# A change to a kernel

A Trainium2 kernel in Tile. Each change is traced through the code before it is run; then its result is given, and at the end why.

## The inputs

From the reference program:

~~~python
D_MODEL = 1024
BATCH = 1
SEQ = 512
DEPTH = 2
EPS = 1e-6
D_FF = 4 * D_MODEL
CONV_CH = D_MODEL // 2
CONV_WIDTH = 31
ATTN_HEAD_DIM = 64
ATTN_HEADS = (D_MODEL // 2) // ATTN_HEAD_DIM
ATTN_WIDTH = ATTN_HEADS * ATTN_HEAD_DIM
MOBA_BLOCK = 256
MOBA_TOP_K = 3
MOBA_Q_CHUNK = 32
AB_IN_WIDTH = 2 * CONV_CH + 3 * ATTN_WIDTH
AB_OUT_WIDTH = CONV_CH + ATTN_WIDTH
LRU_WIDTH = D_MODEL
LRU_HEADS = 8
LRU_BLOCK = LRU_WIDTH // LRU_HEADS
LRU_CONV_WIDTH = 4
LRU_C = 8.0
N_EVEN = (DEPTH + 1) // 2
N_ODD = DEPTH // 2
CHUNK = 64
N_META = 16
ROPE_THETA = 10000.0
A_HEADS = 4
A_DK = 128
A_DV = 128
A_CONV = 4
B_HEADS = 4
B_DH = 128
IDX_HEADS = 8
IDX_DIM = 64
TOPK_MAX = 256
TOPK_DIV = 4
Q_BLOCK = 64
D_FF_2 = 2816
FFN_CONV = 3
A_WIDTH = A_HEADS * A_DV
B_WIDTH = B_HEADS * B_DH
IN_SPLITS = (A_HEADS * A_DK, A_HEADS * A_DK, A_WIDTH, A_WIDTH, A_HEADS, A_HEADS,
             B_WIDTH, B_DH, B_DH, IDX_HEADS * IDX_DIM, IDX_DIM, IDX_HEADS)
IN_COLS = sum(IN_SPLITS)
def setup_inputs(seed=0):
    out = dict(first_inputs(seed))
    for name, value in second_inputs(seed + 1).items():
        if name != "x":
            out[name + "_2"] = value
    return out
def setup_inputs(seed=0):
    import zlib
    import numpy as np
    out = dict(_drawn_inputs(seed))
    spreads = {}
    factors = {'ab_ln_g': 3.021,
     'ab_ln_b': 5.101,
     'c_b_r': 8.0,
     'c_b_i': 8.0,
     'a_out_norm_2': 5.944,
     'q_norm_2': 8.0,
     'k_norm_2': 8.0,
     'kidx_norm_2': 5.868,
     'norm_ffn_2': 2.877}
    for name, (base, spread) in spreads.items():
        noise = np.random.default_rng([zlib.crc32(name.encode()), seed]).standard_normal(out[name].shape)
        drawn = base * np.exp(spread * noise) if base else spread * noise
        out[name] = __import__('jax').numpy.asarray(drawn.astype(out[name].dtype))
    for name, factor in factors.items():
        out[name] = (out[name] * factor).astype(out[name].dtype)
    return out
~~~

## The kernel

This version passes the check below. Parts that the changes do not touch are left out, as marked.

~~~python
import math
from contextlib import ExitStack
import numpy as np
import concourse.bass as bass
import concourse.tile as tile
from concourse import mybir
F32 = mybir.dt.float32
F32R = mybir.dt.float32r
I32 = mybir.dt.int32
AF = mybir.ActivationFunctionType
ALU = mybir.AluOpType
AX = mybir.AxisListType
PSUM = bass.MemoryType.PSUM
P = 128
D = 1024
KB = D // P
S = 512
META = 16
T2 = S + META
EPS = 1e-6
NEG = -1.0e30
SQ2PI = math.sqrt(2.0 / math.pi)
class K:
    def __init__(self, ctx, tc, a):
        self.tc, self.nc, self.a = tc, tc.nc, a
        self.V, self.S, self.G, self.PE = tc.nc.vector, tc.nc.scalar, tc.nc.gpsimd, tc.nc.tensor
        self.cp = ctx.enter_context(tc.tile_pool(name="const", bufs=1))
        self.xp = ctx.enter_context(tc.tile_pool(name="xp", bufs=1))
        self.sp = ctx.enter_context(tc.tile_pool(name="sp", bufs=2))
        self.wp = ctx.enter_context(tc.tile_pool(name="wp", bufs=2))
        self.lo = tc.nc.vector
        self.pending = None
        self.n = 0
    def name(self, s):
        self.n += 1
        return f"{s}_{self.n}"
    def t(self, pool, shape, tag, dt=F32, bufs=None):
        kw = {} if bufs is None else {"bufs": bufs}
        return pool.tile(shape, dt, name=self.name(tag), tag=tag, **kw)
    def setup(self):
        nc, cp = self.nc, self.cp
        self.ident = cp.tile([P, P], F32, name="ident")
        nc.sync.dma_start(self.ident, self.a["c_ident"])
        self.ones = cp.tile([P, P], F32, name="ones")
        self.G.memset(self.ones, 1.0)
    def load_vectors(self, groups):
        nc = self.nc
        self.vec = {}
        for gi, rows in enumerate(groups):
# ... lines 50 to 57 left out
            c = self.cp.tile([P, P], F32, name=f"vcols{gi}")
            self.S.copy(c[:, :n], ps[:, :n])
            for name, ap, cnt in rows:
                self.vec[name] = (c, self.vec[name][1])
    def col(self, name, i):
        c, n = self.vec[name]
        return c[:, n + i:n + i + 1]
    def cols(self, name, i, n):
        c, o = self.vec[name]
        return c[:, o + i:o + i + n]
    def aux(self, tag="a"):
        return self.t(self.pp, [P, 512], tag, bufs=2)
    def weight(self, ap, kb, cols, lo_engine=None):
        raw = self.t(self.wp, [P, KB * P], "wraw", bufs=3)
        hi = self.t(self.wp, [P, KB * P], "whi", F32R)
        lo = self.t(self.wp, [P, KB * P], "wlo", F32R)
        n = kb * cols
        self.nc.sync.dma_start(raw[:, :n].rearrange("p (k c) -> p k c", k=kb),
                               ap.rearrange("(k p) c -> p k c", p=P))
        self.S.copy(hi[:, :n], raw[:, :n])
        (lo_engine or self.lo).tensor_tensor(lo[:, :n], raw[:, :n], hi[:, :n].bitcast(F32), op=ALU.subtract)
        r = lambda x: x[:, :n].rearrange("p (k c) -> p k c", k=kb)
        return r(hi), r(lo)
    def mm(self, T):
        if T == S:
            if self.wide:
                ps = self.t(self.pp, [P, 2, 512], "mm", bufs=2)[:, 0, :]
            else:
                ps = self.t(self.pp, [P, 512], "mm", bufs=2)
            return ps, [(ps, 0, S)], ps
        ps = self.t(self.pp, [P, 2, 512], "mm", bufs=2)
        h = T2 // 2
        return ps[:, :, :h], [(ps[:, 0, :h], 0, h), (ps[:, 1, :h], h, T2)], ps
    def v3(self, x, T):
        return x if T == S else x.rearrange("p (a t) -> p a t", a=2)
    def dense(self, w, parts, T, evac, first=0, order=None):
        kb = len(parts)
        for b in range(w.shape[1] // P):
            view, halves, ps = self.mm(T)
            n = 0
            for k0 in range(0, kb, KB):
                k1 = min(kb, k0 + KB)
                wh, wl = self.weight(w[P * k0:P * k1, P * b:P * b + P], k1 - k0, P)
                for k in order or range(k0, k1):
                    xh, xl = parts[k]
                    for wt, xt in ((wh, xh), (wh, xl), (wl, xh)):
                        for o, t0, t1 in halves:
                            self.PE.matmul(o, lhsT=wt[:, k - k0, :], rhs=xt[:, t0:t1],
                                           start=n == 0, stop=n == 3 * kb - 1)
                        n += 1
            self.flush()
            evac(first + b, view)
    def flush(self):
        if self.pending:
            f, self.pending = self.pending, None
            f()
    def split(self, x, hi, lo, lo_engine=None, hi_engine=None):
        if hi_engine is self.V:
            self.V.tensor_copy(hi, x)
        else:
            self.S.copy(hi, x)
        (lo_engine or self.V).tensor_tensor(lo, x, hi.bitcast(F32), op=ALU.subtract)
    def norm_begin(self, T):
        self.xparts = [(self.t(self.xp, [P, T2], f"xh{k}", F32R)[:, :T],
                        self.t(self.xp, [P, T2], f"xl{k}", F32R)[:, :T]) for k in range(KB)]
        self.sacc = self.t(self.xp, [P, T2], "sacc")[:, :T]
    def norm_block(self, kb, gain, T):
        x = self.x[kb][:, T2 - T:]
        hi, lo = self.xparts[kb]
        self.S.activation(hi, x, AF.Copy, scale=gain)
        self.V.scalar_tensor_tensor(lo, x, gain, hi.bitcast(F32), op0=ALU.mult, op1=ALU.subtract)
        if kb == 0:
            self.S.activation(self.sacc, x, AF.Square)
        else:
            sq = self.t(self.sp, [P, T2], "sq")[:, :T]
            self.S.activation(sq, x, AF.Square)
            (self.V if kb == KB - 1 else self.G).tensor_tensor(self.sacc, self.sacc, sq, op=ALU.add)
    def rsqrt(self, x, shape, tag):
        V = self.V
        y = self.t(self.sp, shape, tag + "y")
        u = self.t(self.sp, shape, tag + "u")
        yi, xi = y.bitcast(I32), x.bitcast(I32)
        V.tensor_scalar(yi, xi, 1, None, op0=ALU.logical_shift_right)
        V.tensor_scalar(yi, yi, -1.0, float(0x5f3759df), op0=ALU.mult, op1=ALU.add)
        for _ in range(3):
            V.tensor_tensor(u, y, y, op=ALU.mult)
            V.scalar_tensor_tensor(u, u, -0.5, x, op0=ALU.mult, op1=ALU.mult)
            V.scalar_tensor_tensor(y, u, 1.5, y, op0=ALU.add, op1=ALU.mult)
        return y
    def tok_tiles(self, T):
        off = T - S
        r = [(i, off + P * i, P) for i in range(S // P)]
        return r + ([(4, 0, META)] if off else [])
    def col_sums(self, acc, T, scale, bias):
        ps = self.aux()
        for i, t0, n in self.tok_tiles(T):
            self.PE.matmul(ps[:n, i:i + 1], lhsT=acc[:, t0:t0 + n], rhs=self.ones[:, 0:1], start=True, stop=True)
        c = self.t(self.sp, [P, 5], "csum")
        if T != S:
            self.G.memset(c, 1.0)
            self.V.tensor_scalar(c[:META, 4:5], ps[:META, 4:5], scale, bias, op0=ALU.mult, op1=ALU.add)
        self.V.tensor_scalar(c[:, :4], ps[:, :4], scale, bias, op0=ALU.mult, op1=ALU.add)
        return c if T != S else c[:, :4]
    def spread(self, r, T, tag):
        dg = self.t(self.sp, [P, 4, P], "diag", bufs=1)
        self.V.tensor_tensor(dg, self.ident[:, None, :].to_broadcast([P, 4, P]),
                             r[:, :4, None].to_broadcast([P, 4, P]), op=ALU.mult)
        ps = self.aux()
        self.PE.matmul(ps, lhsT=self.ones, rhs=dg.rearrange("p a b -> p (a b)"), start=True, stop=True)
        bc = self.t(self.xp, [P, T2], tag)[:, :T]
        self.S.copy(bc[:, T - S:], ps)
        if T != S:
            dm = self.t(self.sp, [META, META], "diagm", bufs=1)
            self.V.tensor_scalar(dm, self.ident[:META, :META], r[:META, 4:5], None, op0=ALU.mult)
            pm = self.aux()
            self.PE.matmul(pm[:, :META], lhsT=self.ones[:META, :], rhs=dm, start=True, stop=True)
            self.S.copy(bc[:, :META], pm[:, :META])
        return bc
    def norm_end(self, T):
        c = self.col_sums(self.sacc, T, 1.0 / D, EPS)
        self.rT = self.rsqrt(c, list(c.shape), "rn")
        self.rbc = self.spread(self.rT, T, "rbc")
    def load_x(self, nxt):
        nc = self.nc
        self.x = [self.t(self.xp, [P, T2], f"x{k}") for k in range(KB)]
        nxt.begin()
        with self.tc.tile_pool(name="xin", bufs=1) as xi:
            xin = [self.t(xi, [P, D], f"xin{i}") for i in range(4)]
            for i in range(4):
                nc.sync.dma_start(xin[i], self.a["x"][0, P * i:P * i + P, :])
            for k in range(KB):
                ps = self.aux()
                for i in range(4):
                    self.PE.transpose(ps[:, P * i:P * i + P], xin[i][:, P * k:P * k + P], self.ident)
                self.V.tensor_copy(self.x[k][:, META:], ps)
                nxt.block(k)
        nxt.end()
    def residual(self, nb, ps, T, half=False):
        x = self.x[nb][:, T2 - T:]
        self.V.scalar_tensor_tensor(self.v3(x, T), ps, 0.5 if half else 1.0, self.v3(x, T), op0=ALU.mult, op1=ALU.add)
    def mixer_ab(self, nxt):
        a, V, S_, G, PE = self.a, self.V, self.S, self.G, self.PE
        w_in, w_out = a["ab_w_in"][0], a["ab_w_out"][0]
        with ExitStack() as es:
            mp = es.enter_context(self.tc.tile_pool(name="ab", bufs=1))
            wk = es.enter_context(self.tc.tile_pool(name="abw", bufs=2))
# ... lines 204 to 213 left out
            def ev_val(b, ps):
                V.tensor_tensor(val[b], ps, self.rbc, op=ALU.mult)
            def ev_gate(b, ps):
                g = self.t(wk, [P, S], "gate")
                V.tensor_tensor(g, ps, self.rbc, op=ALU.mult)
                S_.activation(g, g, AF.Tanh, scale=0.5)
                G.memset(z[b][:, :30], 0.0)
                V.scalar_tensor_tensor(z[b][:, 30:], g, 1.0, val[b], op0=ALU.add, op1=ALU.mult)
            def conv(b):
                cacc[b] = self.t(mp, [P, S], f"val{b}")
                for j in range(31):
                    w = cw[:, j * 4 + b:j * 4 + b + 1]
                    if j == 0:
                        V.tensor_scalar(cacc[b], z[b][:, 0:S], w, None, op0=ALU.mult)
                    else:
                        V.scalar_tensor_tensor(cacc[b], z[b][:, j:j + S], w, cacc[b], op0=ALU.mult, op1=ALU.add)
# ... lines 230 to 235 left out
            def ev_qk(b, ps):
                V.tensor_tensor(qk[b], ps, self.rbc, op=ALU.mult)
            def ev_v(b, ps):
                t = self.t(wk, [P, S], "gate")
                V.tensor_tensor(t, ps, self.rbc, op=ALU.mult)
                pt = self.aux("b")
                for i in range(4):
                    PE.transpose(pt[:, P * i:P * i + P], t[:, P * i:P * i + P], self.ident)
                for i in range(4):
                    S_.copy(vt[i][:, P * b:P * b + P], pt[:, P * i:P * i + P])
            def scores(p, i):
                W = P * (i + 1)
# ... lines 248 to 263 left out
            def values(p, i, s, m):
                W = P * (i + 1)
# ... lines 266 to 323 left out
            def ev(nb, ps):
                self.residual(nb, ps, S)
                nxt.block(nb)
            self.dense(w_out, yp, S, ev, order=[4, 5, 6, 7, 0, 1, 2, 3])
            nxt.end()
    def mlp1(self, l, nxt):
        a, V, S_, G = self.a, self.V, self.S, self.G
        w_up, w_down = a["w_up"][l], a["w_down"][l]
        with ExitStack() as es:
            hp = es.enter_context(self.tc.tile_pool(name="hid", bufs=1))
            wk = es.enter_context(self.tc.tile_pool(name="hidw", bufs=2))
# ... lines 335 to 339 left out
                def up(b, ps):
                    t = self.t(wk, [P, S], "relu")
                    S_.activation(t, ps, AF.Relu)
                    V.tensor_tensor(t, t, t, op=ALU.mult)
                    self.split(t, *hid[b], hi_engine=V)
# ... lines 345 to 349 left out
                def down(nb, ps):
                    t = self.t(wk, [P, S], "down")
                    V.tensor_tensor(t, ps, r2, op=ALU.mult)
                    V.tensor_tensor(self.x[nb][:, META:], self.x[nb][:, META:], t, op=ALU.add)
                    if half:
                        nxt.block(nb)
                self.dense(w_down[2048 * half:2048 * half + 2048, :], hid, S, down)
            nxt.end()
    def mixer_c(self, nxt):
        a, V, S_, G, PE = self.a, self.V, self.S, self.G, self.PE
        w_in, w_out = a["c_w_in"][0], a["c_w_out"][0]
        with ExitStack() as es:
            mp = es.enter_context(self.tc.tile_pool(name="lru", bufs=1))
            wk = es.enter_context(self.tc.tile_pool(name="lruw", bufs=2))
# ... lines 364 to 408 left out
            def ev_g(b, ps):
                g = self.t(wk, [P, S], "gg")
                u = self.t(wk, [P, S], "gu")
                V.tensor_tensor(g, ps, self.rbc, op=ALU.mult)
                S_.activation(u, g, AF.Square)
                V.tensor_scalar(u, u, 0.044715 * SQ2PI, SQ2PI, op0=ALU.mult, op1=ALU.add)
                G.tensor_tensor(u, u, g, op=ALU.mult)
                S_.activation(u, u, AF.Tanh)
                V.scalar_tensor_tensor(g, u, 1.0, g, op0=ALU.add, op1=ALU.mult)
                V.scalar_tensor_tensor(g, g, 0.5, h[b], op0=ALU.mult, op1=ALU.mult)
                yp[b] = (self.t(mp, [P, S], f"wt{b}", F32R), self.t(mp, [P, S], f"yl{b}", F32R))
                self.split(g, *yp[b])
            self.dense(w_in[:, 0:1024], self.xparts, S, ev_g)
            nxt.begin()
            def ev(nb, ps):
                self.residual(nb, ps, S)
                nxt.block(nb)
            self.dense(w_out, yp, S, ev)
            nxt.end()
    def softplus(self, pool, x, sign, shape):
        V, S_ = self.V, self.S
# ... lines 430 to 435 left out
        V.tensor_tensor(e, e, x, op=ALU.min)
        S_.activation(e, e, AF.Exp)
        V.tensor_scalar(u, e, 1.0, None, op0=ALU.add)
        S_.activation(l, u, AF.Ln)
        V.tensor_scalar(d, u, 1.0, None, op0=ALU.subtract)
        V.tensor_scalar(r, d, 0.0, None, op0=ALU.is_equal)
        V.tensor_tensor(l, l, r, op=ALU.add)
        V.tensor_tensor(d, d, r, op=ALU.add)
        V.reciprocal(d, d)
        V.tensor_tensor(l, l, d, op=ALU.mult)
        V.tensor_tensor(l, l, e, op=ALU.mult)
        V.tensor_scalar(r, x, sign, 0.0, op0=ALU.mult, op1=ALU.max)
        V.tensor_tensor(r, r, l, op=ALU.add)
        return r
    def load_meta(self):
        with self.tc.tile_pool(name="meta", bufs=1) as mp:
            m = self.t(mp, [META, D], "meta")
            self.nc.scalar.dma_start(m, self.a["meta_tokens_2"])
            ps = self.aux()
            for k in range(KB):
                self.PE.transpose(ps[:, META * k:META * k + META], m[:, P * k:P * k + P], self.ident[:META, :META])
            for k in range(KB):
                self.S.copy(self.x[k][:, :META], ps[:, META * k:META * k + META])
    def turn_begin(self):
        self.norm_begin(T2)
        self.gg = self.t(self.xp, [P, KB], "gg")
        self.V.tensor_tensor(self.gg, self.cols("final_norm", 0, KB), self.cols("norm_mix", 0, KB), op=ALU.mult)
        self.sacc1 = self.t(self.xp, [P, T2], "sacc1")[:, :S]
    def turn_block(self, kb):
        S_, V, G = self.S, self.V, self.G
# ... lines 466 to 476 left out
        S_.activation(s1, x, AF.Square)
        if kb:
            G.tensor_tensor(self.sacc, self.sacc, sq, op=ALU.add)
            G.tensor_tensor(self.sacc1, self.sacc1, s1, op=ALU.add)
    def turn_end(self):
        V = self.V
        r1 = self.rsqrt(self.col_sums(self.sacc1, S, 1.0 / D, EPS), [P, 4], "rf")
        c = self.col_sums(self.sacc, T2, 1.0 / D, 0.0)
        q = self.t(self.sp, [P, 4], "r1sq")
        V.tensor_tensor(q, r1, r1, op=ALU.mult)
        V.tensor_tensor(c[:, :4], c[:, :4], q, op=ALU.mult)
        V.tensor_scalar(c, c, EPS, None, op0=ALU.add)
        rT = self.rsqrt(c, [P, 5], "rn")
        V.tensor_tensor(rT[:, :4], rT[:, :4], r1, op=ALU.mult)
        self.rT = rT
        self.rbc = self.spread(rT, T2, "rbc")
        f = self.spread(r1, S, "sacc1")
        for k in range(KB):
            x = self.x[k][:, META:]
            V.scalar_tensor_tensor(x, x, self.col("final_norm", k), f, op0=ALU.mult, op1=ALU.mult)
    def rope(self, raw, tab, rot, out, pool):
        h = T2 // 2
        t = self.t(pool, [P, T2], "ac")
        for a in range(2):
            ps = self.aux()
            c = slice(h * a, h * a + h)
            self.PE.matmul(ps[:, :h], lhsT=rot, rhs=raw[:, c], start=True, stop=True)
            self.V.tensor_tensor(t[:, c], ps[:, :h], tab[1][:, c], op=ALU.mult)
        self.G.tensor_tensor(raw, raw, tab[0], op=ALU.mult)
        self.V.tensor_tensor(out, raw, t, op=ALU.add)
    def mixer_2(self, l, nxt):
        a, V, S_, G, PE, nc = self.a, self.V, self.S, self.G, self.PE, self.nc
        w_in = a["w_in_2"][l]
        H4 = range(4)
        tiles = [(4, 0, META)] + [(i, META + P * i, P) for i in range(4)]
        with ExitStack() as es:
            pool = lambda name, bufs=1, e=es: e.enter_context(
                self.tc.tile_pool(name=f"{name}{l}", bufs=bufs, reuse_waits="tile"))
# ... lines 515 to 537 left out
            G.memset(sq5, 1.0)
            def ev_iq(b, ps):
                raw = self.t(wk, [P, 3 + T2], "ax")[:, :T2]
                S_.copy(self.v3(raw, T2), ps)
                self.rope(raw, tabI, self.rotI, iq[b], wk)
            def squares(ps, h, wantp):
                q = self.t(wk, [P, T2], "sqq")
                S_.activation(self.v3(q, T2), ps, AF.Square)
                for i, t0, n in tiles:
                    PE.matmul(wantp[:n, 5 * h + i:5 * h + i + 1], lhsT=q[:, t0:t0 + n], rhs=self.ones[:, 0:1],
                              start=True, stop=True)
            def ev_qk(name, h, out):
                def ev(b, ps):
                    hh = h + b
                    p5 = self.aux("b")
                    squares(ps, 0, p5)
                    V.tensor_copy(sq5[:, hh, :4], p5[:, :4])
                    V.tensor_copy(sq5[:META, hh, 4:5], p5[:META, 4:5])
                    raw = self.t(wk, [P, 3 + T2], "ax")[:, :T2]
                    S_.activation(self.v3(raw, T2), ps, AF.Copy, scale=self.col(name, l))
                    self.rope(raw, tabA, self.rotA, out[b], wk)
                return ev
            def ev_v(b, ps):
                rT = self.rT
                raw = self.t(wk, [P, 3 + T2], "ax")[:, :T2]
                S_.copy(self.v3(raw, T2), ps)
                for i, t0, n in tiles:
                    pv = self.aux("b")
                    PE.transpose(pv[:n, :P], raw[:, t0:t0 + n], self.ident)
                    S_.activation(vt[:n, i, :], pv[:n, :P], AF.Copy, scale=rT[:n, i:i + 1])
            self.dense(w_in[:, 2824:3336], self.xparts, T2, ev_iq)
            xd = self.xd
            for b in range(KB):
                nc.scalar.dma_start(xd[l, b], self.x[b])
            self.dense(w_in[:, 2568:2696], self.xparts, T2, ev_qk("k_norm", 4, [kT]))
            self.dense(w_in[:, 2056:2568], self.xparts, T2, ev_qk("q_norm", 0, qT))
            self.dense(w_in[:, 2696:2824], self.xparts, T2, ev_v)
            raw = self.t(self.wp, [P, KB * P], "wraw", bufs=3)
            hi = self.t(self.wp, [P, KB * P], "whi", F32R)
            lo = self.t(self.wp, [P, KB * P], "wlo", F32R)
            r3 = lambda x: x[:, :640].rearrange("p (k c) -> p k c", k=KB)
# ... lines 579 to 629 left out
            V.scalar_tensor_tensor(iw, st[:, :, 72:80], 512.0 ** -0.5, rT[:, :, None].to_broadcast([P, 5, 8]),
                                   op0=ALU.mult, op1=ALU.mult)
            V.scalar_tensor_tensor(sq5, sq5, 1.0 / P, rr[:, None, :].to_broadcast([P, 5, 5]), op0=ALU.mult, op1=ALU.mult)
            V.tensor_scalar(sq5, sq5, EPS, None, op0=ALU.add)
            f5 = self.rsqrt(sq5, [P, 5, 5], "f5")
            qsc = self.t(sm, [P, 5, 5], "qsc")
            V.tensor_tensor(qsc, f5, rT[:, None, :].to_broadcast([P, 5, 5]), op=ALU.mult)
            kbc = self.spread(qsc[:, 4, :], T2, "sacc")
            V.tensor_tensor(kT, kT, kbc, op=ALU.mult)
            qn = self.t(sm, [P, 5, 4], "qn")
            qp = self.t(sm, [P, 5, 4], "qp")
            V.tensor_scalar(qp, qsc[:, :4, :].rearrange("p h i -> p i h"), P ** -0.5, None, op0=ALU.mult)
            V.tensor_scalar(qn, qp, -1.0, None, op0=ALU.mult)
            score = [None] + [self.t(ap, [P, P * (i + 1)], f"score{i}") for i in range(1, 4)]
            for i in range(1, 4):
                W = P * (i + 1)
                sc = score[i]
# ... lines 647 to 683 left out
            def ev_z(b, ps):
                z = self.t(wk, [P, T2], "ac")
                t = self.t(wk, [P, T2], "sqq")
                V.tensor_tensor(self.v3(z, T2), ps, self.v3(self.rbc, T2), op=ALU.mult)
                S_.activation(t, z, AF.Tanh, scale=0.5)
                V.scalar_tensor_tensor(sz[b], t, 1.0, z, op0=ALU.add, op1=ALU.mult)
# ... lines 690 to 693 left out
            def select(i):
                W = P * (i + 1)
# ... lines 696 to 715 left out
            def attend(i, t0, n):
                W = META if n == META else META + P * (i + 1)
# ... lines 718 to 763 left out
            T = lambda n: self.t(sm, T54, n)
# ... lines 765 to 809 left out
            def hn(x, n):
                return x[:n, :4 * n].rearrange("p (h c) -> p h c", h=4)
            def h128(x, n):
                return x[:n].rearrange("p (h c) -> p h c", h=4)
            def dn_prep(i, t0, n):
# ... lines 815 to 860 left out
                X, XT = d("X"), d("XT")
# ... lines 862 to 900 left out
                for h in H4:
                    PE.matmul(pw[:, h, :], lhsT=kbe[:n, h, :], rhs=XT[:n, h, :n], start=True, stop=True)
                wT = kbe
                S_.copy(wT[:, :, :n], pw)
                prep[i] = (u, wT, qkT)
            state, n_step = [None], [0]
            def dn_step(i, t0, n):
                u, wT, qkT = prep[i]
                d = lambda tag, bufs=None: self.t(dp, [P, 4, P], tag, bufs=bufs)
                b4 = lambda x, m: x[:n, i, :, None].to_broadcast([n, 4, m])
                st_ = state[0]
                xt = lambda b: self.t(self.xp, [P, T2], f"x{b}")[:, :512].rearrange("p (h c) -> p h c", h=4)
                kd, new = xt(4 + n_step[0] % 2), xt(6 + n_step[0] % 2)
                n_step[0] += 1
                pk = h128(self.aux("b"), n)
                for h in H4:
                    PE.transpose(pk[:, h, :], k2[h][:, t0:t0 + n], self.ident)
                for h in H4:
                    S_.activation(kd[:n, h, :], pk[:, h, :], AF.Copy, scale=kd_[:n, i, h:h + 1])
                if st_ is not None:
                    p1 = h128(self.aux(), n)
                    for h in H4:
                        PE.matmul(p1[:, h, :], lhsT=wT[:, h, :n], rhs=st_[:, h, :], start=True, stop=True)
                    V.tensor_tensor(u[:n], u[:n], p1, op=ALU.subtract)
                pS = h128(self.aux(), P)
                for h in H4:
                    PE.matmul(pS[:, h, :], lhsT=kd[:n, h, :], rhs=u[:n, h, :], start=True, stop=True)
                if st_ is None:
                    V.tensor_copy(new, pS)
                else:
                    G.tensor_tensor(new, st_, el[:, i, :, None].to_broadcast([P, 4, P]), op=ALU.mult)
                    V.tensor_tensor(new, new, pS, op=ALU.add)
                state[0] = new
                o = d("ct", 2)
                po = h128(self.aux("b"), n)
                for h in H4:
                    PE.matmul(po[:, h, :], lhsT=qkT[:n, h, :n], rhs=u[:n, h, :], start=True, stop=True)
                if st_ is not None:
                    pa = h128(self.aux("b"), n)
                    for h in H4:
                        PE.matmul(pa[:, h, :], lhsT=q2[h][:, t0:t0 + n], rhs=st_[:, h, :], start=True, stop=True)
                    V.tensor_tensor(o[:n], pa, b4(eg, P), op=ALU.mult)
                    V.tensor_tensor(o[:n], o[:n], po, op=ALU.add)
                else:
                    V.tensor_copy(o[:n], po)
                ss = self.t(wk, [P, 4], "oss")
                sqt = d("dg", 1)
                for h in H4:
                    S_.activation(sqt[:n, h, :], o[:n, h, :], AF.Square, accum_out=ss[:n, h:h + 1])
                c = self.t(wk, [P, 4], "osc")
                V.tensor_tensor(c[:n], ss[:n], s2[:n, i, :], op=ALU.mult)
                V.tensor_scalar(c[:n], c[:n], EPS, None, op0=ALU.add)
                f = self.rsqrt(c[:n], [n, 4], "osr")
                V.tensor_tensor(c[:n], f, sq[:n, i, :], op=ALU.mult)
                V.tensor_tensor(o[:n], o[:n], c[:n, :, None].to_broadcast([n, 4, P]), op=ALU.mult)
                pt = self.aux("b")[:, :4 * n].rearrange("p (h c) -> p h c", h=4)
                for h in H4:
                    PE.transpose(pt[:, h, :], o[:n, h, :], self.ident[:n, :n])
                t = d("t1", 2)
                for h in H4:
                    V.scalar_tensor_tensor(t[:, h, :n], pt[:, h, :], hg, sz[h][:, t0:t0 + n], op0=ALU.mult, op1=ALU.mult)
                for h in H4:
                    hi, lo = oparts[h]
                    S_.copy(hi[:, t0:t0 + n], t[:, h, :n])
                    G.tensor_tensor(lo[:, t0:t0 + n], t[:, h, :n], hi[:, t0:t0 + n].bitcast(F32), op=ALU.subtract)
# ... lines 966 to 968 left out
            def ev_g(b, ps):
                g = self.t(wk, [P, T2], "ac")
                V.tensor_tensor(self.v3(g, T2), ps, self.v3(self.rbc, T2), op=ALU.mult)
                S_.activation(g, g, AF.Tanh, bias=self.bgh[:, 16 * l + b:16 * l + b + 1], scale=0.5)
                nc.scalar.dma_start(gd[l, b], g)
            self.dense(a["w_gate_2"][l], self.xparts, T2, ev_g)
            oparts = [(self.t(self.xp, [P, T2], f"xh{b}", F32R), self.t(self.xp, [P, T2], f"xl{b}", F32R)) for b in range(8)]
            for h in H4:
                self.split(ob[h], *oparts[4 + h])
            for t in tiles:
                dn_step(*t)
            yt = [self.t(mp, [P, T2], n, F32R) for n in [f"qkv{b}" for b in range(12)] + [f"sz{b}" for b in H4]]
            y = list(zip(yt[:8], yt[8:]))
            for b in range(8):
                cs = slice(P * b, P * b + P)
                t = []
                for br, wn in enumerate(("w_branch_a_2", "w_branch_b_2")):
                    wh, wl = self.weight(a[wn][l][:, cs], 4, P)
                    g = self.t(wk, [P, 3 + T2], "ax")[:, :T2]
                    nc.sync.dma_start(g, gd[l, 8 * br + b])
                    view, halves, ps = self.mm(T2)
                    for k in H4:
                        xh, xl = oparts[4 * br + k]
                        for j, (wt, xt) in enumerate(((wh, xh), (wh, xl), (wl, xh))):
                            for o, t0, t1 in halves:
                                PE.matmul(o, lhsT=wt[:, k, :], rhs=xt[:, t0:t1], start=k == 0 and j == 0,
                                          stop=k == 3 and j == 2)
                    V.scalar_tensor_tensor(self.v3(g, T2), self.v3(g, T2), 1.0, view, op0=ALU.add, op1=ALU.mult)
                    t.append(g)
                V.tensor_tensor(t[0], t[0], t[1], op=ALU.add)
                self.split(t[0], *y[b])
            self.x = [self.t(self.xp, [P, T2], f"x{b}") for b in range(KB)]
            for b in range(KB):
                nc.scalar.dma_start(self.x[b], xd[l, b])
            nxt.begin()
            def ev(nb, ps):
                self.residual(nb, ps, T2, half=True)
                nxt.block(nb)
            self.dense(a["w_out_2"][l], y, T2, ev)
            nxt.end()
    def mlp2(self, l, nxt, out=None):
        a, V, S_, G = self.a, self.V, self.S, self.G
        w_up, w_down = a["w_up_2"][l], a["w_down_2"][l]
        F = w_up.shape[1] // 2
        NB = F // P // 2
        with ExitStack() as es:
            hp = es.enter_context(self.tc.tile_pool(name=f"hid2{l}", bufs=1))
            wk = es.enter_context(self.tc.tile_pool(name=f"hid2w{l}", bufs=2))
# ... lines 1017 to 1019 left out
            TD = S if out is not None else T2
# ... lines 1021 to 1036 left out
                def up(b, ps):
                    c = gt[b]
                    V.tensor_tensor(self.v3(c, T2), self.v3(c, T2), ps, op=ALU.mult)
                    self.split(c, *hid[b], hi_engine=V)
# ... lines 1041 to 1050 left out
                def down(nb, ps):
                    t = self.t(wk, [P, T2], "down")[:, T2 - TD:]
                    x = self.x[nb][:, T2 - TD:]
                    V.tensor_tensor(self.v3(t, TD), ps, self.v3(rh[:, T2 - TD:], TD), op=ALU.mult)
                    V.tensor_tensor(x, x, t, op=ALU.add)
                    if half:
                        if out is None:
                            nxt.block(nb)
                        else:
                            out(nb, wk)
# ... lines 1061 to 1064 left out
    def store(self, out):
        def put(nb, pool):
            ps = self.aux()
            for i in range(4):
                self.PE.transpose(ps[:, P * i:P * i + P], self.x[nb][:, META + P * i:META + P * i + P], self.ident)
            o = self.t(pool, [P, 4, P], "outt")
            self.S.copy(o.rearrange("p a b -> p (a b)"), ps)
            self.nc.sync.dma_start(out[0].rearrange("(i p) d -> p i d", p=P)[:, :, P * nb:P * nb + P], o)
        return put
    def fcol(self, l, j, b):
        return self.col(f"conv_ffn{l}", 22 * j + b)
    def setup2(self):
        nc, cp, a = self.nc, self.cp, self.a
        ld = lambda name, shape, src: (lambda t: (nc.scalar.dma_start(t, src), t)[1])(cp.tile(shape, F32, name=name))
        self.rotA = ld("rotA", [P, P], a["c_rot"][0])
        self.rotI = ld("rotI", [P, P], a["c_rot"][1])
        self.triu = ld("triu", [P, P], a["c_mask"][0])
        self.mneg = ld("mneg", [P, P], a["c_mask"][1])
        self.mask0 = ld("mask0", [P, P], a["c_mask"][2])
        self.lmask = ld("lmask", [P, 7, P], a["c_mask"][3:10].rearrange("a p c -> p a c"))
        self.bgh = cp.tile([P, 32], F32, name="bgh")
        self.V.tensor_scalar(self.bgh, self.cols("b_gate", 0, 32), 0.5, None, op0=ALU.mult)
class Norm:
    def __init__(self, k, name, l, T):
        self.k, self.name, self.l, self.T = k, name, l, T
    def begin(self):
        self.k.norm_begin(self.T)
    def block(self, b):
        self.k.norm_block(b, self.k.col(self.name, KB * self.l + b), self.T)
    def end(self):
        self.k.pending = lambda: self.k.norm_end(self.T)
class Turn:
    def __init__(self, k):
        self.k, self.begin, self.block = k, k.turn_begin, k.turn_block
    def end(self):
        self.k.pending = self.k.turn_end
def consts():
    p, c = np.arange(P)[:, None], np.arange(512)[None, :]
    d = (p - (c - 384)).astype(np.float32)
    f4 = np.float32
    def rope(dim):
        inv = f4(1.0) / (f4(10000.0) ** (np.arange(0, dim, 2, dtype=f4) / f4(dim)))
        ang = np.arange(T2, dtype=f4)[:, None] * inv[None, :].astype(f4)
        return np.cos(ang).astype(f4), np.sin(ang).astype(f4)
    ca, sa = rope(128)
    ci, si = rope(64)
    rep = lambda t, n: np.ascontiguousarray(np.concatenate([t.T] * n, 0))
    tok = lambda t: np.stack([t[META + P * i:META + P * i + P] for i in range(4)]
                             + [np.concatenate([t[:META], np.zeros((P - META, 32), f4)])], 1)
    rot = np.zeros((2, P, P), f4)
    for m in range(P):
        k = m + 64 if m < 64 else m - 64
        rot[0, k, m] = -1.0 if m < 64 else 1.0
        k = m + 32 if m % 64 < 32 else m - 32
        rot[1, k, m] = -1.0 if m % 64 < 32 else 1.0
    r, q = np.arange(P)[:, None], np.arange(P)[None, :]
    ms = [r <= q, np.where(r <= q, 0.0, NEG), np.where((r < 64) & (q >= 64), NEG, 0.0)]
    for lev in range(7):
        b = 1 << lev
        ms.append((r // (2 * b) == q // (2 * b)) & ((r // b) % 2 == 0) & ((q // b) % 2 == 1))
    return {"c_ident": np.eye(P, dtype=f4),
            "c_alibi": np.where(d >= 0, -d, f4(NEG)).astype(f4),
            "c_ropeA": np.stack([rep(ca, 2), rep(sa, 2)]),
            "c_ropeI": np.stack([rep(ci, 4), rep(si, 4)]),
            "c_ropeT": np.ascontiguousarray(np.stack([tok(ci), tok(si)], 1)),
            "c_rot": rot,
            "c_mask": np.stack([np.asarray(m, dtype=f4) for m in ms])}
def body(tc, a, out):
    with ExitStack() as ctx:
        k = K(ctx, tc, a)
        dr = ctx.enter_context(tc.tile_pool(name="dr", bufs=1, space=bass.MemoryType.DRAM))
        k.gd = dr.tile([2, 16, P, T2], F32, name="gd")
        k.xd = dr.tile([2, KB, P, T2], F32, name="xd")
# ... lines 1138 to 1140 left out
        with tc.tile_pool(name="ps1", bufs=1, space=PSUM) as k.pp:
# ... lines 1142 to 1160 left out
        with tc.tile_pool(name="ps2", bufs=1, space=PSUM) as k.pp:
# ... lines 1162 to 1166 left out
def kernel(**inputs):
# ... lines 1168 to 1171 left out
    for name, value in {**inputs, **consts()}.items():
        v = np.ascontiguousarray(value)
        arrays["in_" + name] = v
        a[name] = nc.dram_tensor("in_" + name, v.shape, mybir.dt.from_np(v.dtype), kind="ExternalInput").ap()
    out = nc.dram_tensor("out_0", (1, S, D), F32, kind="ExternalOutput").ap()
# ... lines 1177 to 1181 left out
~~~

## The check

Each version is built for the chip and then run in the instruction-level simulator with its race detector on. The run must end, and the outputs must be finite and agree with the reference within bounds. A version can fail by a data race, a semaphore race, a deadlock, NaN or inf, wrong values, a read of memory that it has not written, or a refusal by the build. The simulator fills memory that was never written with NaN and refuses most reads of bytes that still belong to an earlier tile. Tile gives a tile its slot at its first write; tiles of one tag take their slots in the order in which the code first writes them, while other ready work may be reordered; a deadlock over slots is found when the kernel is built. The race detector takes semaphore waits and drains, with what follows from them, as order. Queue order serves between TensorE's matmuls and transposes, except in the row-tile case below; on another engine it does not order a compute instruction's write after an earlier compute instruction's read, whatever the distance. It also counts as data races, when nothing orders them, two engines on one PSUM bank and 32-partition quadrant, reads included; two matmuls from different row tiles of one tiling mode into one bank and quadrant; and two Pool instructions in which different Q7 cores both read or both write the same 16 partitions, the cores being counted from each operand's start partition. A wait on an engine's compute instruction covers its earlier compute instructions. Most reads of SBUF or PSUM bytes last written under another tensor's name are refused, padding included.

## Change 1, to the kernel above

~~~diff
--- before.py
+++ after.py
@@ -29,7 +29,7 @@
         self.sp = ctx.enter_context(tc.tile_pool(name="sp", bufs=2))
         self.wp = ctx.enter_context(tc.tile_pool(name="wp", bufs=2))
         self.lo = tc.nc.vector
-        self.pending = None
+        self.pending, self.held = [], []
         self.n = 0
     def name(self, s):
         self.n += 1
@@ -90,7 +90,7 @@
         return ps[:, :, :h], [(ps[:, 0, :h], 0, h), (ps[:, 1, :h], h, T2)], ps
     def v3(self, x, T):
         return x if T == S else x.rearrange("p (a t) -> p a t", a=2)
-    def dense(self, w, parts, T, evac, first=0, order=None):
+    def dense(self, w, parts, T, evac, first=0, order=None, early=False):
         kb = len(parts)
         for b in range(w.shape[1] // P):
             view, halves, ps = self.mm(T)
@@ -102,15 +102,24 @@
                     xh, xl = parts[k]
                     for wt, xt in ((wh, xh), (wh, xl), (wl, xh)):
                         for o, t0, t1 in halves:
-                            self.PE.matmul(o, lhsT=wt[:, k - k0, :], rhs=xt[:, t0:t1],
-                                           start=n == 0, stop=n == 3 * kb - 1)
+                            ins = self.PE.matmul(o, lhsT=wt[:, k - k0, :], rhs=xt[:, t0:t1],
+                                                 start=n == 0, stop=n == 3 * kb - 1)
                         n += 1
-            self.flush()
-            evac(first + b, view)
-    def flush(self):
+            self.product_done(ins, lambda b=b, view=view: evac(first + b, view), early)
+    def product_done(self, ins, evac, early=False):
+        if early:
+            evac()
+        else:
+            self.held.append(evac)
         if self.pending:
-            f, self.pending = self.pending, None
-            f()
+            with self.tc.issue_after(ins.ins):
+                self.pending.pop(0)()
+        if not self.need_r():
+            held, self.held = self.held, []
+            for f in held:
+                f()
+    def need_r(self):
+        return any(getattr(f, "first", False) for f in self.pending)
     def split(self, x, hi, lo, lo_engine=None, hi_engine=None):
         if hi_engine is self.V:
             self.V.tensor_copy(hi, x)
@@ -158,25 +167,36 @@
             self.V.tensor_scalar(c[:META, 4:5], ps[:META, 4:5], scale, bias, op0=ALU.mult, op1=ALU.add)
         self.V.tensor_scalar(c[:, :4], ps[:, :4], scale, bias, op0=ALU.mult, op1=ALU.add)
         return c if T != S else c[:, :4]
-    def spread(self, r, T, tag):
+    def diag(self, r, T):
         dg = self.t(self.sp, [P, 4, P], "diag", bufs=1)
         self.V.tensor_tensor(dg, self.ident[:, None, :].to_broadcast([P, 4, P]),
                              r[:, :4, None].to_broadcast([P, 4, P]), op=ALU.mult)
+        if T == S:
+            return dg, None
+        dm = self.t(self.sp, [META, META], "diagm", bufs=1)
+        self.V.tensor_scalar(dm, self.ident[:META, :META], r[:META, 4:5], None, op0=ALU.mult)
+        return dg, dm
+    def spread(self, dg, T, tag):
+        dg, dm = dg
         ps = self.aux()
         self.PE.matmul(ps, lhsT=self.ones, rhs=dg.rearrange("p a b -> p (a b)"), start=True, stop=True)
         bc = self.t(self.xp, [P, T2], tag)[:, :T]
         self.S.copy(bc[:, T - S:], ps)
         if T != S:
-            dm = self.t(self.sp, [META, META], "diagm", bufs=1)
-            self.V.tensor_scalar(dm, self.ident[:META, :META], r[:META, 4:5], None, op0=ALU.mult)
             pm = self.aux()
             self.PE.matmul(pm[:, :META], lhsT=self.ones[:META, :], rhs=dm, start=True, stop=True)
             self.S.copy(bc[:, :META], pm[:, :META])
         return bc
     def norm_end(self, T):
-        c = self.col_sums(self.sacc, T, 1.0 / D, EPS)
-        self.rT = self.rsqrt(c, list(c.shape), "rn")
-        self.rbc = self.spread(self.rT, T, "rbc")
+        v = {}
+        def sums():
+            c = self.col_sums(self.sacc, T, 1.0 / D, EPS)
+            self.rT = self.rsqrt(c, list(c.shape), "rn")
+            v["d"] = self.diag(self.rT, T)
+        def bc():
+            self.rbc = self.spread(v["d"], T, "rbc")
+        sums.first = bc.first = True
+        self.pending = [sums, bc]
     def load_x(self, nxt):
         nc = self.nc
         self.x = [self.t(self.xp, [P, T2], f"x{k}") for k in range(KB)]
@@ -480,20 +500,26 @@
             G.tensor_tensor(self.sacc1, self.sacc1, s1, op=ALU.add)
     def turn_end(self):
         V = self.V
-        r1 = self.rsqrt(self.col_sums(self.sacc1, S, 1.0 / D, EPS), [P, 4], "rf")
-        c = self.col_sums(self.sacc, T2, 1.0 / D, 0.0)
-        q = self.t(self.sp, [P, 4], "r1sq")
-        V.tensor_tensor(q, r1, r1, op=ALU.mult)
-        V.tensor_tensor(c[:, :4], c[:, :4], q, op=ALU.mult)
-        V.tensor_scalar(c, c, EPS, None, op0=ALU.add)
-        rT = self.rsqrt(c, [P, 5], "rn")
-        V.tensor_tensor(rT[:, :4], rT[:, :4], r1, op=ALU.mult)
-        self.rT = rT
-        self.rbc = self.spread(rT, T2, "rbc")
-        f = self.spread(r1, S, "sacc1")
-        for k in range(KB):
-            x = self.x[k][:, META:]
-            V.scalar_tensor_tensor(x, x, self.col("final_norm", k), f, op0=ALU.mult, op1=ALU.mult)
+        v = {}
+        def sums():
+            c1 = self.col_sums(self.sacc1, S, 1.0 / D, EPS)
+            c = self.col_sums(self.sacc, T2, 1.0 / D, 0.0)
+            V.scalar_tensor_tensor(c[:, :4], c1, EPS, c[:, :4], op0=ALU.mult, op1=ALU.add)
+            V.tensor_scalar(c[:, 4:5], c[:, 4:5], EPS, None, op0=ALU.add)
+            self.rT = self.rsqrt(c, [P, 5], "rn")
+            v["c1"] = c1
+            v["d"] = self.diag(self.rT, T2)
+        def bc():
+            self.rbc = self.spread(v["d"], T2, "rbc")
+            v["d1"] = self.diag(self.rsqrt(v["c1"], [P, 4], "rf"), S)
+        def bc1():
+            v["f"] = self.spread(v["d1"], S, "sacc1")
+        def final(k):
+            for k in (k, k + 1):
+                x = self.x[k][:, META:]
+                V.scalar_tensor_tensor(x, x, self.col("final_norm", k), v["f"], op0=ALU.mult, op1=ALU.mult)
+        sums.first = bc.first = True
+        self.pending = [sums, bc, bc1] + [lambda k=k: final(k) for k in range(0, KB, 2)]
     def rope(self, raw, tab, rot, out, pool):
         h = T2 // 2
         t = self.t(pool, [P, T2], "ac")
@@ -565,10 +591,8 @@
                     pv = self.aux("b")
                     PE.transpose(pv[:n, :P], raw[:, t0:t0 + n], self.ident)
                     S_.activation(vt[:n, i, :], pv[:n, :P], AF.Copy, scale=rT[:n, i:i + 1])
-            self.dense(w_in[:, 2824:3336], self.xparts, T2, ev_iq)
+            self.dense(w_in[:, 2824:3336], self.xparts, T2, ev_iq, early=True)
             xd = self.xd
-            for b in range(KB):
-                nc.scalar.dma_start(xd[l, b], self.x[b])
             self.dense(w_in[:, 2568:2696], self.xparts, T2, ev_qk("k_norm", 4, [kT]))
             self.dense(w_in[:, 2056:2568], self.xparts, T2, ev_qk("q_norm", 0, qT))
             self.dense(w_in[:, 2696:2824], self.xparts, T2, ev_v)
@@ -634,12 +658,15 @@
             f5 = self.rsqrt(sq5, [P, 5, 5], "f5")
             qsc = self.t(sm, [P, 5, 5], "qsc")
             V.tensor_tensor(qsc, f5, rT[:, None, :].to_broadcast([P, 5, 5]), op=ALU.mult)
-            kbc = self.spread(qsc[:, 4, :], T2, "sacc")
+            kbc = self.spread(self.diag(qsc[:, 4, :], T2), T2, "sacc")
             V.tensor_tensor(kT, kT, kbc, op=ALU.mult)
             qn = self.t(sm, [P, 5, 4], "qn")
             qp = self.t(sm, [P, 5, 4], "qp")
             V.tensor_scalar(qp, qsc[:, :4, :].rearrange("p h i -> p i h"), P ** -0.5, None, op0=ALU.mult)
             V.tensor_scalar(qn, qp, -1.0, None, op0=ALU.mult)
+            assert not self.pending
+            for b in range(KB):
+                nc.scalar.dma_start(xd[l, b], self.x[b])
             score = [None] + [self.t(ap, [P, P * (i + 1)], f"score{i}") for i in range(1, 4)]
             for i in range(1, 4):
                 W = P * (i + 1)
@@ -903,43 +930,48 @@
                 wT = kbe
                 S_.copy(wT[:, :, :n], pw)
                 prep[i] = (u, wT, qkT)
-            state, n_step = [None], [0]
+            xt = lambda b: self.t(self.xp, [P, T2], f"x{b}")[:, :512].rearrange("p (h c) -> p h c", h=4)
+            state = [None]
+            kds = {}
+            def dn_keys(i, t0, n):
+                kd = xt(4 + i % 2)
+                pk = h128(self.aux("b"), n)
+                for h in H4:
+                    PE.transpose(pk[:, h, :], k2[h][:, t0:t0 + n], self.ident)
+                for h in H4:
+                    S_.activation(kd[:n, h, :], pk[:, h, :], AF.Copy, scale=kd_[:n, i, h:h + 1])
+                kds[i] = kd
             def dn_step(i, t0, n):
                 u, wT, qkT = prep[i]
-                d = lambda tag, bufs=None: self.t(dp, [P, 4, P], tag, bufs=bufs)
-                b4 = lambda x, m: x[:n, i, :, None].to_broadcast([n, 4, m])
-                st_ = state[0]
-                xt = lambda b: self.t(self.xp, [P, T2], f"x{b}")[:, :512].rearrange("p (h c) -> p h c", h=4)
-                kd, new = xt(4 + n_step[0] % 2), xt(6 + n_step[0] % 2)
-                n_step[0] += 1
-                pk = h128(self.aux("b"), n)
-                for h in H4:
-                    PE.transpose(pk[:, h, :], k2[h][:, t0:t0 + n], self.ident)
-                for h in H4:
-                    S_.activation(kd[:n, h, :], pk[:, h, :], AF.Copy, scale=kd_[:n, i, h:h + 1])
+                st_, new = state[0], xt(6 + i % 2)
                 if st_ is not None:
                     p1 = h128(self.aux(), n)
                     for h in H4:
                         PE.matmul(p1[:, h, :], lhsT=wT[:, h, :n], rhs=st_[:, h, :], start=True, stop=True)
                     V.tensor_tensor(u[:n], u[:n], p1, op=ALU.subtract)
+                    G.tensor_tensor(new, st_, el[:, i, :, None].to_broadcast([P, 4, P]), op=ALU.mult)
                 pS = h128(self.aux(), P)
                 for h in H4:
-                    PE.matmul(pS[:, h, :], lhsT=kd[:n, h, :], rhs=u[:n, h, :], start=True, stop=True)
+                    PE.matmul(pS[:, h, :], lhsT=kds[i][:n, h, :], rhs=u[:n, h, :], start=True, stop=True)
                 if st_ is None:
                     V.tensor_copy(new, pS)
                 else:
-                    G.tensor_tensor(new, st_, el[:, i, :, None].to_broadcast([P, 4, P]), op=ALU.mult)
                     V.tensor_tensor(new, new, pS, op=ALU.add)
                 state[0] = new
+                return u, st_
+            def dn_out(i, t0, n, u, st_):
+                qkT = prep[i][2]
+                d = lambda tag, bufs=None: self.t(dp, [P, 4, P], tag, bufs=bufs)
                 o = d("ct", 2)
-                po = h128(self.aux("b"), n)
-                for h in H4:
-                    PE.matmul(po[:, h, :], lhsT=qkT[:n, h, :n], rhs=u[:n, h, :], start=True, stop=True)
                 if st_ is not None:
                     pa = h128(self.aux("b"), n)
                     for h in H4:
                         PE.matmul(pa[:, h, :], lhsT=q2[h][:, t0:t0 + n], rhs=st_[:, h, :], start=True, stop=True)
-                    V.tensor_tensor(o[:n], pa, b4(eg, P), op=ALU.mult)
+                    V.tensor_tensor(o[:n], pa, eg[:n, i, :, None].to_broadcast([n, 4, P]), op=ALU.mult)
+                po = h128(self.aux("b"), n)
+                for h in H4:
+                    PE.matmul(po[:, h, :], lhsT=qkT[:n, h, :n], rhs=u[:n, h, :], start=True, stop=True)
+                if st_ is not None:
                     V.tensor_tensor(o[:n], o[:n], po, op=ALU.add)
                 else:
                     V.tensor_copy(o[:n], po)
@@ -953,10 +985,12 @@
                 f = self.rsqrt(c[:n], [n, 4], "osr")
                 V.tensor_tensor(c[:n], f, sq[:n, i, :], op=ALU.mult)
                 V.tensor_tensor(o[:n], o[:n], c[:n, :, None].to_broadcast([n, 4, P]), op=ALU.mult)
+                return o
+            def dn_store(i, t0, n, o):
                 pt = self.aux("b")[:, :4 * n].rearrange("p (h c) -> p h c", h=4)
                 for h in H4:
                     PE.transpose(pt[:, h, :], o[:n, h, :], self.ident[:n, :n])
-                t = d("t1", 2)
+                t = self.t(dp, [P, 4, P], "t1", bufs=2)
                 for h in H4:
                     V.scalar_tensor_tensor(t[:, h, :n], pt[:, h, :], hg, sz[h][:, t0:t0 + n], op0=ALU.mult, op1=ALU.mult)
                 for h in H4:
@@ -975,28 +1009,44 @@
             oparts = [(self.t(self.xp, [P, T2], f"xh{b}", F32R), self.t(self.xp, [P, T2], f"xl{b}", F32R)) for b in range(8)]
             for h in H4:
                 self.split(ob[h], *oparts[4 + h])
-            for t in tiles:
-                dn_step(*t)
-            yt = [self.t(mp, [P, T2], n, F32R) for n in [f"qkv{b}" for b in range(12)] + [f"sz{b}" for b in H4]]
-            y = list(zip(yt[:8], yt[8:]))
-            for b in range(8):
-                cs = slice(P * b, P * b + P)
-                t = []
-                for br, wn in enumerate(("w_branch_a_2", "w_branch_b_2")):
-                    wh, wl = self.weight(a[wn][l][:, cs], 4, P)
-                    g = self.t(wk, [P, 3 + T2], "ax")[:, :T2]
-                    nc.sync.dma_start(g, gd[l, 8 * br + b])
-                    view, halves, ps = self.mm(T2)
-                    for k in H4:
-                        xh, xl = oparts[4 * br + k]
-                        for j, (wt, xt) in enumerate(((wh, xh), (wh, xl), (wl, xh))):
-                            for o, t0, t1 in halves:
-                                PE.matmul(o, lhsT=wt[:, k, :], rhs=xt[:, t0:t1], start=k == 0 and j == 0,
-                                          stop=k == 3 and j == 2)
-                    V.scalar_tensor_tensor(self.v3(g, T2), self.v3(g, T2), 1.0, view, op0=ALU.add, op1=ALU.mult)
-                    t.append(g)
-                V.tensor_tensor(t[0], t[0], t[1], op=ALU.add)
-                self.split(t[0], *y[b])
+            dn_keys(*tiles[0])
+            outs = []
+            for n, t in enumerate(tiles):
+                if n < 4:
+                    dn_keys(*tiles[n + 1])
+                us = dn_step(*t)
+                if len(outs) == 2:
+                    dn_store(*outs.pop(0))
+                outs.append((*t, dn_out(*t, *us)))
+            for o in outs:
+                dn_store(*o)
+            def branch(br, b):
+                wn = ("w_branch_a_2", "w_branch_b_2")[br]
+                wh, wl = self.weight(a[wn][l][:, P * b:P * b + P], 4, P)
+                g = self.t(wk, [P, 3 + T2], "ax")[:, :T2]
+                nc.sync.dma_start(g, gd[l, 8 * br + b])
+                view, halves, ps = self.mm(T2)
+                for k in H4:
+                    xh, xl = oparts[4 * br + k]
+                    for j, (wt, xt) in enumerate(((wh, xh), (wh, xl), (wl, xh))):
+                        for o, t0, t1 in halves:
+                            PE.matmul(o, lhsT=wt[:, k, :], rhs=xt[:, t0:t1], start=k == 0 and j == 0,
+                                      stop=k == 3 and j == 2)
+                return g, view
+            tb = []
+            for b in range(KB):
+                g, ps = branch(1, b)
+                t = self.t(mp, [P, T2], f"qkv{4 + b}")
+                V.scalar_tensor_tensor(self.v3(t, T2), self.v3(g, T2), 1.0, ps, op0=ALU.add, op1=ALU.mult)
+                tb.append(t)
+            y = []
+            hi_tags = [f"qkv{b}" for b in H4] + [f"sz{b}" for b in H4]
+            for b in range(KB):
+                g, ps = branch(0, b)
+                V.scalar_tensor_tensor(self.v3(g, T2), self.v3(g, T2), 1.0, ps, op0=ALU.add, op1=ALU.mult)
+                V.tensor_tensor(g, g, tb[b], op=ALU.add)
+                y.append((self.t(mp, [P, T2], hi_tags[b], F32R), self.t(mp, [P, T2], f"qkv{4 + b}", F32R)))
+                self.split(g, *y[b])
             self.x = [self.t(self.xp, [P, T2], f"x{b}") for b in range(KB)]
             for b in range(KB):
                 nc.scalar.dma_start(self.x[b], xd[l, b])
@@ -1092,12 +1142,12 @@
     def block(self, b):
         self.k.norm_block(b, self.k.col(self.name, KB * self.l + b), self.T)
     def end(self):
-        self.k.pending = lambda: self.k.norm_end(self.T)
+        self.k.norm_end(self.T)
 class Turn:
     def __init__(self, k):
         self.k, self.begin, self.block = k, k.turn_begin, k.turn_block
     def end(self):
-        self.k.pending = self.k.turn_end
+        self.k.turn_end()
 def consts():
     p, c = np.arange(P)[:, None], np.arange(512)[None, :]
     d = (p - (c - 384)).astype(np.float32)
~~~

### Trace

1. The diff, hunk by hunk.
   - `__init__`: `pending` becomes a list, and `held` is new.
   - `dense`, `product_done`, `need_r`: evacuations are queued in `held`, one pending piece runs after each product under `issue_after`, and `flush` is gone. This touches PSUM tag `mm` (bufs 2).
   - `diag`/`spread`/`norm_end`: the diagonal build is split off. Tags `diag`, `diagm` (bufs 1), `csum`, `rny`, `rbc`.
   - `turn_end`: new formula, pieces `sums`, `bc`, `bc1`, four `final`. Tags `csum`, `rfy`, `sacc1`, `x{k}`.
   - `mixer_2`: first dense gets `early=True`, the `xd` stores move later, and `kbc` uses `diag`.
   - `dn_keys`/`dn_step`/`dn_out`/`dn_store`: step split and pipelined. Tags `x4`..`x7` in `xp` (bufs 1), `ct`, `t1`, PSUM `a` and `b`.
   - Branch loop: branch b goes first, with results in `qkv4`..`qkv11`; `y` tags are permuted.
   - `Norm.end`, `Turn.end`: call directly.

2. Can the held evacuations starve `mm`? After a norm, `self.pending = [sums, bc]`. Product 0 appends e0 and pops `sums`; `bc.first` is true, so e0 stays. Product 1 takes the second `mm` slot, appends e1 and pops `bc`; `need_r` is false, so e0 and e1 run. Product 2 then needs e0's slot, and e0 has already been written in the code. At most two views are held against `bufs=2`. The lambda binds `b=b, view=view`, and `evac` and `first` are parameters of that call. This one closes.

3. Does `Turn` drain before the `assert`? There are seven pieces: sums, bc, bc1, final(0), final(2), final(4), final(6). The dense over `2824:3336` has 4 products, which run sums, bc, bc1, final(0). `k_norm` has 1 product (final(2)) and `q_norm` has 4 (final(4), final(6), then none). The list is empty before `assert not self.pending`. `ev_iq` with `early` reads neither `self.rbc` nor `self.rT`, so its position before `sums` costs no value.

4. Is the new formula the same number? Old: r1/sqrt(c·r1² + EPS). With c1 = 1/r1², this equals 1/sqrt(c + EPS·c1). The code computes `c1 * EPS + c[:, :4]`, and column 4 gets `EPS` added. `c1` stays in a `csum` slot until `bc` reads it; `csum` has two slots and `sums` takes exactly two. `diag` with one slot is taken for rT, read by the `spread` matmul in `bc`, and only then rewritten for r1. No wrong value arises here.

5. The moved stores: `nc.scalar.dma_start(xd[l, b], self.x[b])` comes after all `final` pieces, so the stored x is the scaled one as before. Lines 579 to 629 lie between the old place and the new one and are left out; nothing is assumed about them.

6. The delta loop order. `tiles = [(4, 0, META)] + [(i, META + P * i, P) for i in range(4)]`, so i runs 4, 0, 1, 2, 3. The removed code used `n_step[0] % 2`, giving kd tags x4, x5, x4, x5, x4 and new tags x6, x7, x6, x7, x6. The new code uses `i % 2`.
   - kd: i=4 → x4, i=0 → x4, i=1 → x5, i=2 → x4, i=3 → x5.
   - new: i=4 → x6, i=0 → x6, i=1 → x7, i=2 → x6, i=3 → x7.
   The first two trips share a parity, because 4 and 0 are both even. Tags `x{b}` come from `self.xp`, created with `bufs=1`, and `xt` passes no `bufs`: one slot each.

7. Does the kd clash lock up? `dn_keys(*tiles[0])` fills x4. Trip n=0 calls `dn_keys(*tiles[1])`, whose `S_.activation(kd[:n, h, :], ...)` wants x4 again, while `kds[4]` is still to be read by the pS matmul of `dn_step(4)`, later in the code. That matmul needs `kds[4]` and `u` and writes a `pS` tile of tag `a`; it does not depend on the new kd. The waiting `pk` holds one of two `b` slots, and `dn_step(4)` takes none. So the matmul can be scheduled ahead, x4 comes free, and the activations follow. Overlap is lost, but this pair alone makes no cycle.

8. Does the state clash lock up? Trip n=0, i=4: `st_` is None, `new` is tag x6, `V.tensor_copy(new, pS)` gives it the slot, and `state[0] = new`. Trip n=1, i=0: `st_, new = state[0], xt(6 + i % 2)` makes `st_` the x6 tile and `new` another x6 tile, a distinct tile with no slot yet. Its first write is
   `G.tensor_tensor(new, st_, el[:, i, :, None].to_broadcast([P, 4, P]), op=ALU.mult)`.
   That write needs the only x6 slot. The slot comes free when every accessor of `st_` is done, and this same instruction reads `st_`. The instruction waits for a release that waits for the instruction. `dn_out(0)`'s `rhs=st_[:, h, :]` is a further reader, but the first edge already closes the loop.

9. Could the build treat this as an in-place update? `xt` calls `self.t`, hence `pool.tile`, each time; `new` is not an alias of `st_`. Reordering does not help either, because the cycle lies within one instruction. The loop always reaches n=1 with `st_` not None, in every call of `mixer_2`. Later trips (x6→x7, x7→x6, x6→x7) would alternate properly.

10. The remaining places, briefly.
    - `outs` holds two `o` tiles; `dn_store` pops one before the third `dn_out` takes `ct` (bufs 2), so that rotation fits.
    - In `dn_out`, `pa` and then `po` use two `b` slots, with `pa` consumed by the V multiply first.
    - In the branch loop, `tb[b]` sits in `qkv{4+b}` and is read by `V.tensor_tensor(g, g, tb[b], ...)` before `split` first writes the lo tile of the same tag. The add writes `g`, so the old tile can be released first; no self-cycle there.
    - The Pool multiply has SBUF operands only, so the rule that keeps Pool out of PSUM is not broken.

11. Weighing: step 8 is certain on every schedule and is met while the build assigns slots, before any value is simulated. The other places closed on printed lines. The forecast is that the build finds a deadlock over the single slot of tag x6, at the state update of the first full tile after the meta tile.

Verdict before the run: it deadlocks (chance of passing: 3 in 100).

### Result

The version deadlocked.

~~~text
DeadlockException: Deadlock detected!
Tile csum_4036_24828 (needed by I-24829, InstMemset from kernel.py::166) is waiting for a slot of tag 'csum' of pool 'sp' (bufs=2); all of that tag's slots are held by csum_2559_14459, csum_2983_18621.
Tile ax_2378_13330 (needed by I-13331, InstDMACopy from kernel.py::1027) is waiting for a slot of tag 'ax' of pool 'm2w0' (bufs=2); all of that tag's slots are held by ax_2366_13260, ax_2372_13295.
Tile x6_2305_12940 (needed by I-12947, InstTensorTensor from kernel.py::952) is waiting for a slot of tag 'x6' of pool 'xp' (bufs=1); all of that tag's slots are held by x6_2294_12892.
Tile qkv4_2368_13287 (needed by I-13288, InstTensorScalarPtr from kernel.py::1040) is waiting for a slot of tag 'qkv4' of pool 'm20' (bufs=1); all of that tag's slots are held by qkv4_1680_9210.
Tile x4_2471_13850 (needed by I-13858, InstDMACopy from kernel.py::1052) is waiting for a slot of tag 'x4' of pool 'xp' (bufs=1); all of that tag's slots are held by x4_2316_12991.
Tile mm_2379_13332 (needed by I-13333, InstMatmult from kernel.py::1033) is waiting for a slot of tag 'mm' of pool 'ps2' (bufs=2); all of that tag's slots are held by mm_2367_13262, mm_2373_13297.
Tile qkv5_2374_13322 (needed by I-13323, InstTensorScalarPtr from kernel.py::1040) is waiting for a slot of tag 'qkv5' of pool 'm20' (bufs=1); all of that tag's slots are held by qkv5_1681_9211.
Tile whi_2388_13395 (needed by I-13398, InstTensorCopy from kernel.py::77) is waiting for a slot of tag 'whi' of pool 'wp' (bufs=2); all of that tag's slots are held by whi_2376_13325, whi_2382_13360.
Tile wraw_2405_13499 (needed by I-13502, InstDMACopy from kernel.py::75) is waiting for a slot of tag 'wraw' of pool 'wp' (bufs=3); all of that tag's slots are held by wraw_2387_13394, wraw_2393_13429, wraw_2399_13464.
If the tiles on a line above must be live at the same time, raise bufs= for their tag or give some of them another tag.
  line 1227, in kernel: with tile.TileContext(nc) as tc:
~~~

## Trying a fix

Step 8 found this: x6_2305_12940, wanted by I-12947 at line 952, waits for x6_2294_12892, the `st_` that the instruction reads, in pool xp with bufs=1. The parity must follow trip order 4, 0, 1, 2, 3; step 6's same slip in `kd` is mended too.

~~~diff
--- before.py
+++ after.py
@@ -935,5 +935,5 @@
             kds = {}
             def dn_keys(i, t0, n):
-                kd = xt(4 + i % 2)
+                kd = xt(4 + (i + 1) % 5 % 2)
                 pk = h128(self.aux("b"), n)
                 for h in H4:
@@ -944,5 +944,5 @@
             def dn_step(i, t0, n):
                 u, wT, qkT = prep[i]
-                st_, new = state[0], xt(6 + i % 2)
+                st_, new = state[0], xt(6 + (i + 1) % 5 % 2)
                 if st_ is not None:
                     p1 = h128(self.aux(), n)
~~~

`(i + 1) % 5` turns 4, 0, 1, 2, 3 into 0 to 4, so states take x6, x7, x6, x7, x6 and keys x4, x5, x4, x5, x4. Each reused slot's readers, `dn_out` included, stand earlier in the code. No space is added. The csum, ax, mm, qkv4 and weight waits look like work queued behind the state update. A fault hidden in the later half, or among left-out lines, remains the risk. Chance of passing: 84 in 100.

The patched version passed the check.

The run confirms that the tag rotation in the last two edits removes the deadlock; the patched version was not run on a chip. The patch cures the fault and gives up nothing of the change: the split of the step and the early `dn_keys` stay. The `kd` line was not tested alone, so the run does not show that it was needed, and step 7 found no cycle there. No further printed place shows the slip.

## Why change 1 failed

A tile of a single-slot tag cannot get its slot at a write that also reads the tile holding that slot, since the release waits for all readers. The rule comes from the message and the slot rule of the check. Before the change, the counter `n_step[0] % 2` followed the trips and not the tile index, so the old and the new state always had different tags.

On a chip. The build stops while the instructions are being ordered, so no program exists and nothing reaches a chip.

The trace in hindsight. Step 8 decided it, from the tag lists of step 6, which recount correctly. Step 7's finding, that the kd pair on x4 alone makes no cycle, agrees with the message: the x4 holder is `x4_2316_12991`, numbered after the stuck I-12947, and its waiter is a DMA, so the first two kd tiles are not the pair reported. Steps 2, 4 and 10 closed `mm`, `csum` and the `qkv` tags; the message lists these as waiting, but at instructions numbered after I-12947, and the patched version keeps those lines. Step 5 set aside left-out lines and nothing rested on them.

To carry over. When a change replaces a running counter with the tile index to alternate single-slot tags, list the tags in visiting order; two neighbours on one tag deadlock if the new tile's first write reads the old tile, or if any other use of the old tile has to wait for that write.
